# A change to a kernel

A Trainium2 kernel in raw Bass. Each change is traced through the code before it is run; then its result is given, and at the end why.

## The inputs

From the reference program:

~~~python
D_MODEL = 2048
BATCH = 1
SEQ = 512
DEPTH = 2
DEC_BATCH = 8
DEC_SEQ = 4
PAST_LEN = 512
PAGE_SIZE = 128
F32 = jnp.float32
GROUP_W = D_MODEL // 4
RET_HEADS = 4
RET_DV = GROUP_W // RET_HEADS
RET_DK = RET_DV // 2
RET_CHUNK = 128
SB_HEADS = 4
SB_HD = GROUP_W // SB_HEADS
SB_BLOCK = 128
DSA_HEADS = 4
DSA_HD = GROUP_W // DSA_HEADS
IDX_HEADS = 8
IDX_HD = 64
DSA_TOPK_MAX = 256
DSA_BLOCK = 128
DSA_CACHE_W = 2 * DSA_HD + IDX_HD
RW_HD = 64
RW_HEADS = GROUP_W // RW_HD
RW_DECAY_LORA = 96
RW_A_LORA = 96
SHIFT_W = 3 * GROUP_W + RW_DECAY_LORA + RW_A_LORA
RW_LN_EPS = 64e-5
NORM_EPS = 1e-6
ROPE_BASE = 10000.0
IN_COLS = sum(n for _, n in COL_SIZES)
kernel_name = 'hybrid_ret_sb_dsa_rwkv7_step'
_drawn_inputs = setup_inputs
def setup_inputs(seed: int = 0) -> dict:
    key = jax.random.key(seed)
    ks = jax.random.split(key, 24)
    n_pages = PAST_LEN // PAGE_SIZE
    n_used = DEC_BATCH * n_pages
    n_pool = n_used + max(1, n_used // 4)
    nrm = lambda k, s, sc: sc * jax.random.normal(k, s, F32)
    x_prompt = nrm(ks[0], (BATCH, SEQ, D_MODEL), 1.0)
    x_sample = nrm(ks[1], (DEC_BATCH, DEC_SEQ, D_MODEL), 1.0)
    cache_sb_kv = nrm(ks[2], (DEPTH, n_pool, PAGE_SIZE, 2, SB_HEADS, SB_HD), 1.0)
    cache_dsa = nrm(ks[3], (DEPTH, n_pool, PAGE_SIZE, DSA_CACHE_W), 1.0)
    state_ret = nrm(ks[4], (DEPTH, DEC_BATCH, RET_HEADS, RET_DK, RET_DV), 0.5)
    state_wkv = nrm(ks[5], (DEPTH, DEC_BATCH, RW_HEADS, RW_HD, RW_HD), 0.3)
    state_shift = nrm(ks[6], (DEPTH, DEC_BATCH, SHIFT_W), 1.0)
    page_table = jax.random.permutation(ks[7], n_pool)[:n_used].reshape(DEC_BATCH, n_pages).astype(jnp.int32)
    norm_g = 1.0 + nrm(ks[8], (DEPTH, D_MODEL), 0.02)
    w_in = nrm(ks[9], (DEPTH, D_MODEL, IN_COLS), D_MODEL ** -0.5)
    shift_mu = jax.random.uniform(ks[10], (DEPTH, SHIFT_W), F32)
    rw_w0 = jax.random.uniform(ks[11], (DEPTH, GROUP_W), F32, -3.0, 0.0)
    rw_w2 = nrm(ks[12], (DEPTH, RW_DECAY_LORA, GROUP_W), 0.5 * RW_DECAY_LORA ** -0.5)
    rw_a0 = nrm(ks[13], (DEPTH, GROUP_W), 0.1)
    rw_a2 = nrm(ks[14], (DEPTH, RW_A_LORA, GROUP_W), 0.5 * RW_A_LORA ** -0.5)
    rw_kk = 0.85 + nrm(ks[15], (DEPTH, GROUP_W), 0.05)
    rw_ka = 1.0 + nrm(ks[16], (DEPTH, GROUP_W), 0.05)
    rw_rk = nrm(ks[17], (DEPTH, RW_HEADS, RW_HD), 0.1)
    rw_lnx_w = 1.0 + nrm(ks[18], (DEPTH, GROUP_W), 0.02)
    rw_lnx_b = nrm(ks[19], (DEPTH, GROUP_W), 0.01)
    w_out = nrm(ks[20], (DEPTH, D_MODEL, D_MODEL), D_MODEL ** -0.5)
    final_g = 1.0 + nrm(ks[21], (D_MODEL,), 0.02)
    return {'x_prompt': x_prompt, 'x_sample': x_sample, 'cache_sb_kv': cache_sb_kv, 'cache_dsa': cache_dsa,
            'state_ret': state_ret, 'state_wkv': state_wkv, 'state_shift': state_shift, 'page_table': page_table,
            'norm_g': norm_g, 'w_in': w_in, 'shift_mu': shift_mu, 'rw_w0': rw_w0, 'rw_w2': rw_w2,
            'rw_a0': rw_a0, 'rw_a2': rw_a2, 'rw_kk': rw_kk, 'rw_ka': rw_ka, 'rw_rk': rw_rk,
            'rw_lnx_w': rw_lnx_w, 'rw_lnx_b': rw_lnx_b, 'w_out': w_out, 'final_g': final_g}
def setup_inputs(seed=0):
    import zlib
    import numpy as np
    out = dict(_drawn_inputs(seed))
    spreads = {}
    factors = {'rw_kk': 3.144, 'rw_lnx_w': 6.727, 'rw_lnx_b': 24.228, 'final_g': 7.618}
    for name, (base, spread) in spreads.items():
        noise = np.random.default_rng([zlib.crc32(name.encode()), seed]).standard_normal(out[name].shape)
        drawn = base * np.exp(spread * noise) if base else spread * noise
        out[name] = jnp.asarray(drawn.astype(out[name].dtype))
    for name, factor in factors.items():
        out[name] = (out[name] * factor).astype(out[name].dtype)
    return out
~~~

## The kernel

This version passes the check below. Parts that the changes do not touch are left out, as marked.

~~~python
from contextlib import ExitStack, contextmanager
from itertools import chain
import numpy as np
import concourse.bass as bass
from concourse import mybir
F32 = mybir.dt.float32
F32R = mybir.dt.float32r
I32 = mybir.dt.int32
ALU = mybir.AluOpType
ACT = mybir.ActivationFunctionType
AX = mybir.AxisListType
P = 128
# ... lines 13 to 16 left out
NB = 8
# ... lines 18 to 22 left out
PAST = 512
PAGES = PAST // P
POOL = 40
# ... lines 26 to 51 left out
    at, parts = {}, []
# ... lines 53 to 56 left out
        at[name] = (sum(x.shape[1] for x in parts), a.shape[1])
# ... lines 58 to 125 left out
class Loads:
    def __init__(self, engine, sem):
        self.engine, self.sem, self.n = engine, sem, 0
    def __call__(self, out, in_):
        self.n += 16
        self.engine.dma_start(out, in_).then_inc(self.sem, 16)
    def wait(self):
        self.engine.wait_ge(self.sem, self.n)
# ... lines 134 to 246 left out
        count = [0] * RAW
# ... lines 248 to 416 left out
        for (before, own), program in zip(self.marks, programs):
# ... lines 418 to 431 left out
LAST = 10 ** 6
# ... lines 433 to 435 left out
def front(nc, k, l):
    with ExitStack() as ctx:
# ... lines 438 to 459 left out
        w_l = k.w_in[bass.ds(l, 1)].rearrange("a (k p) c -> p (a k) c", p=P)
# ... lines 461 to 465 left out
        after = k.front.index(mixers[0].cleared) + 1
# ... lines 467 to 521 left out
class Normalized:
# ... lines 523 to 525 left out
    def sp(self, sp):
        k = self.k
        sp.dma_start(k.prm[:, :], k.prm_spill[bass.ds(self.l, 1)].rearrange("a p n -> (a p) n")).then_inc(self.prm_arrived, 16)
# ... lines 529 to 563 left out
class Output:
    def __init__(self, k, l, take, bank):
# ... lines 566 to 572 left out
        w_l = k.w_out[bass.ds(l, 1)].rearrange("a (k p) c -> p (a k) c", p=P)
# ... lines 574 to 617 left out
def load_parameters(nc, k):
    with ExitStack() as ctx:
# ... lines 620 to 622 left out
        loaded, cleared, stored = k.signals[:3]
        with stage(nc, k.signals) as block:
# ... lines 625 to 628 left out
            def _(sp):
                sp.wait_ge(cleared, 1)
                load = Loads(sp, loaded)
# ... lines 632 to 648 left out
        with stage(nc, k.signals) as block:
            @block.sync
            def _(sp):
                store = Loads(sp, stored)
                for l in range(DEPTH):
                    store(k.prm_spill[l], columns[:, PRM_ROWS * l:PRM_ROWS * l + PRM_ROWS])
                store.wait()
def x_rows(k):
    return k.x_spill.rearrange("p (k t) -> p k t", t=NT)
def store_x(nc, k):
    stored, *rest = k.signals
    with ExitStack() as ctx:
        _, ps = scope(nc, ctx)
        squares = Squares(k, iter(rest), ps("first_sums", [P, 2, 512]))
        with stage(nc, k.signals) as block:
            @block.sync
            def _(sp):
                store = Loads(sp, stored)
                store(x_rows(k), k.xT[:, :, :])
                store.wait()
# ... lines 669 to 680 left out
def store_y(nc, k):
    with ExitStack() as ctx:
# ... lines 683 to 701 left out
        with stage(nc, k.signals) as block:
            @block.sync
            def _(sp):
                store = Loads(sp, moved)
                store(k.y_prompt.rearrange("b (a p) d -> p (b a) d", p=P), y[:, 0:QB, :])
                store(k.y_sample.rearrange("b t d -> (b t) d"), y[0:NS, QB, :])
                store.wait()
# ... lines 709 to 712 left out
class Retention:
    def __init__(self, k, l, take, stream, bank, left):
# ... lines 715 to 718 left out
        self.loaded, self.stored, self.spread, self.advanced = (next(take) for _ in range(4))
        self.squared, self.summed, self.logged, self.powered, self.cleared = (next(take) for _ in range(5))
        at = 8 * NT
        self.ft = k.R0[:, 0:at].rearrange("p (s t) -> p s t", t=NT)
# ... lines 723 to 734 left out
        k, ft, bank = self.k, self.ft, self.bank
# ... lines 736 to 875 left out
        k, ft, bank = self.k, self.ft, self.bank
# ... lines 877 to 912 left out
                g = bank[64 * r:64 * r + 64, 2, 256 * j + P * r:256 * j + P * r + P]
                if c == 0:
                    last = dve.tensor_copy(s, g)
                else:
                    last = dve.scalar_tensor_tensor(s, s, float(np.exp(P * LOG_G[h])), g, ALU.mult, ALU.add)
            last.then_inc(self.carried, 1)
            yield
        dve.wait_ge(self.scored, QB + 1)
        dve.tensor_tensor(self.att_s, bank[0:NS, 0:2, 0:2 * NS], k.c("ret_mask_s")[0:NS].rearrange("p (r c) -> p r c", r=2), ALU.mult).then_inc(self.masked, 1)
        yield
        yield
        dve.wait_ge(self.made, QB + 1)
        dve.wait_ge(self.loaded, 16 * 2 * NB)
        for h in range(4):
            r = h % 2
            dve.wait_ge(self.grown, QB + h + 1)
            for q in range(2):
                s = self.state_s[64 * r:64 * r + 64, 4 * q:4 * q + 4, h // 2, :]
                last = dve.scalar_tensor_tensor(s, s, float(np.exp(DS * LOG_G[h])),
                                                bank[64 * r:64 * r + 64, 2 + q, :].rearrange("p (s e) -> p s e", e=P), ALU.mult, ALU.add)
            last.then_inc(self.advanced, 1)
            yield
        for i in range(4):
            yield
            dve.wait_ge(self.powered, i + 1)
            dve.tensor_tensor(k.mix[:, i, :], k.mix[:, i, :], self.sq[:, i, :], ALU.mult)
        yield
        meet(dve, self.left, 1)
    def pool(self, pool):
        k, ft = self.k, self.ft
        pool.wait_ge(self.stream.ready, KT)
        pool.memset(self.state, 0.0).then_inc(self.cleared, 1)
        pool.memset(self.qdz, 0.0).then_inc(self.cleared, 1)
        for i in range(4):
            pool.wait_ge(self.swapped, i + 1)
            pool.tensor_tensor(ft[:, i, :], ft[:, i, :], k.c("cosT"), ALU.mult).then_inc(self.cosined, 1)
        pool.wait_ge(self.rotated, 2)
        pool.wait_ge(self.cleared, 2)
        dec, dec_s = k.c("qdecT").rearrange("p (j t) -> p j t", j=2), k.c("qdecT_s").rearrange("p (j t) -> p j t", j=2)
        for j in range(2):
            if j:
                pool.wait_ge(self.decayed, 3)
            pool.tensor_tensor(self.qd[:, j, 0:NP].rearrange("p (c t) -> p c t", t=P), ft[:, j, 0:NP].rearrange("p (c t) -> p c t", t=P),
                               dec[:, j, :].unsqueeze(1).to_broadcast([P, QB, P]), ALU.mult).then_inc(self.decayed, 1)
            for r in range(2):
                half = slice(64 * r, 64 * r + 64)
                pool.wait_ge(self.decayed, 3 * j + 1 + r)
                pool.tensor_tensor(self.qdz[half, r, j, :].rearrange("p (s t) -> p s t", t=DS), ft[half, j, NP:NT].rearrange("p (s t) -> p s t", t=DS),
                                   dec_s[half, j, :].unsqueeze(1).to_broadcast([64, NB, DS]), ALU.mult).then_inc(self.decayed, 1)
        pool.wait_ge(self.values, TT)
        pool.wait_ge(self.rotated, 4)
        pool.wait_ge(self.decayed, 6)
        for h in range(4):
            if h >= 2:
                pool.wait_ge(self.grown, QB + h - 1)
            pool.tensor_tensor(self.vx[:, h % 2], self.v[0:NS, QB, P * h:P * h + P].unsqueeze(1).to_broadcast([NS, NB, P]),
                               k.c("seq_of")[0:NS].unsqueeze(2).to_broadcast([NS, NB, P]), ALU.mult).then_inc(self.spread, 1)
        meet(pool, self.left, 1)
        yield
    def sp(self, sp):
        k, l = self.k, self.l
        load, store = Loads(sp, self.loaded), Loads(sp, self.stored)
        sp.wait_ge(self.stream.ready, KT)
# ... lines 976 to 989 stand in the diff
    def __init__(self, k, l, take, stream, bank, left):
        self.k, self.l, self.stream, self.bank, self.left = k, l, stream, bank, left
        self.turned_v, self.turned_s, self.rowed_v, self.rowed_s, self.stored = (next(take) for _ in range(5))
        self.scored, self.lowered, self.sized, self.shrunk, self.opened, self.stepped, self.logged = (next(take) for _ in range(7))
        self.weighted, self.summed_up, self.exped, self.own, self.applied, self.kept = (next(take) for _ in range(6))
        self.paged, self.turned, self.copied_v, self.copied_s, self.matched = (next(take) for _ in range(5))
        self.missed, self.summed, self.added, self.left_over, self.consumed = (next(take) for _ in range(5))
        self.loaded = [next(take) for _ in range(RING_P)]
        self.ft = k.R1[:, 0:12 * NT].rearrange("p (s t) -> p s t", t=NT)
        self.kv = k.R0[:, 0:5120].rearrange("p (a c) -> p a c", c=1024)
        self.logs = k.R0[:, 5120:7680].rearrange("p (x n) -> p x n", x=2)
        self.miss = k.R0[:, 7680:10240].rearrange("p (x n) -> p x n", x=2)
        self.pages = k.R0[:, 0:4096].rearrange("p (a x) -> p a x", x=512)
        self.keys = k.R0[:, 5120:7168].rearrange("p (x h t) -> p x h t", x=4, h=4)
        self.logs_s, self.miss_s, self.low_s = (k.R0[:, 7168 + 640 * i:7808 + 640 * i].rearrange("p (g c) -> p g c", g=5) for i in range(3))
        self.cache = k.cache_sb_kv.rearrange("l n t u h d -> (l n) t u (h d)")
        self.starts = [sum(NP - P * c for c in range(b)) for b in range(QB + 1)]
    def blk(self, t, h, b, lo=0, hi=None):
        return t[:, h % 2, self.starts[b] + lo:(self.starts[b + 1] if hi is None else self.starts[b] + hi)]
    def z_samples(self):
        return (self.bank[:, 2, :].rearrange("p (g c) -> p g c", g=4), self.bank[0:NS, 3, 0:P])
    def paged_and_new(self, t):
        return (t[:, 0:4, :], t[0:NS, 4, :])
    def pe(self, pe):
        k, ft, bank, kv = self.k, self.ft, self.bank, self.kv
        self.stream.tile_kept(pe, 19)
        for n in range(2 * TT):
            a, u = divmod(n, 2)
            rows, cols = tokens(a)
            if n >= 4:
                pe.wait_ge(self.rowed_v if n % 2 == 0 else self.rowed_s, n // 2 - 1)
            for s in range(4):
                last = pe.transpose(bank[0:rows, n % 4, P * s:P * s + P], ft[:, 4 + 4 * u + s, cols], k.c("ident"))
            last.then_inc(self.turned_v if n % 2 == 0 else self.turned_s, 1)
            yield 3
        def score(h, b):
            u = QB * h + b
            if u >= 2:
                pe.wait_ge(self.lowered, u - 1)
            pe.matmul(bank[:, u % 2, 0:NP - P * b], ft[:, 4 + h, P * b:P * b + P], ft[:, h, P * b:NP], start=True, stop=True).then_inc(self.scored, 1)
        def after(h, b):
            u = QB * h + b
            if u >= 1:
                pe.wait_ge(self.summed_up, u)
            out = bank[:, 2, :]
            last = pe.matmul(out[:, 0:NP - P * b], k.c("later"), self.blk(self.miss, h, b), start=True, stop=(b == QB - 1))
            for c in range(b + 1, QB):
                last = pe.matmul(out[:, P * (c - b):NP - P * b], k.c("ones"), self.blk(self.miss, h, c), start=False, stop=(c == QB - 1))
            last.then_inc(self.weighted, 1)
        pe.wait_ge(self.rowed_v, TT)
        pe.wait_ge(self.rowed_s, TT)
        for b in range(QB + 1):
            if b < QB:
                score(0, b)
            yield 4
        for h in range(4):
            pe.wait_ge(self.logged, QB * (h + 1))
            for b in range(QB + 1):
                if b < QB:
                    after(h, b)
                    if h + 1 < 4:
                        score(h + 1, b)
# ... lines 1052 to 1064 left out
        for u in range(NB * PAGES + 1):
            if u < NB * PAGES:
# ... lines 1067 to 1069 left out
                for h in range(4):
                    last = pe.transpose(bank[:, u % 2, P * h:P * h + P], self.pages[:, u % RING_P, P * h:P * h + P], k.c("ident"))
                last.then_inc(self.turned, 1)
            if u >= 1:
                s, p = divmod(u - 1, PAGES)
# ... lines 1075 to 1085 left out
        for p in range(PAGES):
            out = bank[:, 0, P * p:P * p + P]
            pe.matmul(out, k.c("later"), self.miss_s[:, p, :], start=True, stop=False)
            for q in range(p + 1, PAGES):
# ... lines 1090 to 1097 left out
        for u in range(NB * PAGES):
            s, p = divmod(u, PAGES)
            w = NB * PAGES + u
            pe.wait_ge(self.loaded[w % RING_P], 16 * (w // RING_P + 1))
            for h in range(4):
                col = NS * h + DS * s
                last = pe.matmul(bank[:, 3, col:col + DS], self.pages[:, w % RING_P, P * h:P * h + P], self.logs_s[:, p, col:col + DS],
                                 start=False, stop=(p == PAGES - 1), skip_group_check=True)
# ... lines 1106 to 1110 left out
    def act(self, act):
# ... lines 1112 to 1150 left out
        for u in range(NB * PAGES + 1):
            if u < NB * PAGES and u % 2:
# ... lines 1153 to 1170 left out
        yield LAST
        act.wait_ge(self.consumed, NB * PAGES)
        act.copy(k.mix[:, 0:4, NP:NT], bank[:, 3, 0:P].rearrange("p (h t) -> p h t", h=4)).then_inc(self.kept, 1)
        meet(act, self.left, 2)
    def dve(self, dve):
# ... lines 1176 to 1189 left out
            dve.tensor_tensor(g[:, 0:P], g[:, 0:P], k.c("before"), ALU.mult).then_inc(self.logged, 1)
# ... lines 1191 to 1217 left out
        for u in range(NB * PAGES + 1):
            if u < NB * PAGES and u % 2 == 0:
# ... lines 1220 to 1224 left out
        dve.wait_ge(self.matched, NB * PAGES)
# ... lines 1226 to 1241 left out
        paged, new = self.paged_and_new(self.logs_s)
        dve.tensor_tensor(paged, paged, bank[:, 0, :].rearrange("p (g c) -> p g c", g=4), ALU.add).then_inc(self.added, 1)
# ... lines 1244 to 1247 left out
        yield LAST
# ... lines 1249 to 1256 left out
                last = pool.tensor_tensor(w, w, k.c("before"), ALU.mult)
# ... lines 1258 to 1260 left out
    def sp(self, sp):
        k, l = self.k, self.l
        store = Loads(sp, self.stored)
        def load_page(w):
            u, which = w % (NB * PAGES), w // (NB * PAGES)
            if RING_P <= w < NB * PAGES + RING_P:
                sp.wait_ge(self.turned, w - RING_P + 1)
            elif w >= RING_P:
                sp.wait_ge(self.consumed, w - NB * PAGES - RING_P + 1)
            page = sp.value_load(k.pages[0:1, u:u + 1], min_val=0, max_val=POOL - 1)
            sp.dma_start(self.pages[:, w % RING_P, :], self.cache[bass.ds(l * POOL + page, 1), :, which].rearrange("a t x -> (a t) x")).then_inc(self.loaded[w % RING_P], 16)
# ... lines 1272 to 1274 left out
        for a in range(QB):
            store(k.p_sb[bass.ds(l, 1), 0, a * P:a * P + P].rearrange("a t u h d -> (a t) (u h d)"), self.kv[:, a, :])
        store(k.s_sb[bass.ds(l, 1)].rearrange("a n t u h d -> (a n t) (u h d)"), self.kv[0:NS, QB, :])
        yield QB + 1 + 4 * (QB + 2)
        sp.wait_ge(self.applied, 4)
        store.wait()
        for w in range(RING_P):
            load_page(w)
        for u in range(NB * PAGES + 1):
            yield
            if u < NB * PAGES:
                load_page(RING_P + u)
        yield 2
        for u in range(0, NB * PAGES, 2):
            if u >= 2:
                for w in range(NB * PAGES + RING_P + u - 2, NB * PAGES + RING_P + u):
                    if w < 2 * NB * PAGES:
# ... lines 1292 to 1295 left out
RING_P = 2 * PAGES
# ... lines 1297 to 1302 left out
class Sparse:
    def __init__(self, k, l, take, stream, bank, left):
        self.k, self.l, self.stream, self.bank, self.left = k, l, stream, bank, left
        self.turned_in, self.rowed_v, self.rowed_s, self.weighed, self.stored, self.wv_stored, self.wv_loaded = (next(take) for _ in range(7))
# ... lines 1307 to 1309 left out
        self.paged, self.copied_v, self.copied_s, self.related, self.rectified_s, self.scored, self.finished = (next(take) for _ in range(7))
        self.turned_p, self.copied_p, self.applied_p, self.valued = (next(take) for _ in range(4))
        self.loaded = [next(take) for _ in range(RING_C)]
        self.cleared = next(take)
        self.ft = k.R2[:, 0:12 * NT].rearrange("p (s t) -> p s t", t=NT)
# ... lines 1315 to 1325 left out
        self.pages = k.R1[:, 3976:3976 + 384 * RING_C].rearrange("p (x c) -> p x c", c=384)
# ... lines 1327 to 1336 left out
        self.cache = k.cache_dsa.rearrange("l n t w -> (l n) t w")
    def pe(self, pe):
        k, ft, bank, tm = self.k, self.ft, self.bank, self.tm
# ... lines 1340 to 1351 left out
        def index(q, h):
            u, w, r = 8 * q + h, P * (q + 1), h % 2
            if u >= 1:
                pe.wait_ge(self.rectified, u)
            pe.matmul(bank[:, 0, 0:w], ft[64 * r:64 * r + 64, 7 + h // 2, P * q:P * q + P], ft[64 * r:64 * r + 64, 6, 0:w],
                      start=True, stop=True).then_inc(self.multiplied, 1)
        def attend(q, h):
            u, w = 4 * q + h, P * (q + 1)
            if h < 4:
                if u >= 1:
                    pe.wait_ge(self.biased, u)
                pe.matmul(bank[:, 1, 0:w], ft[:, h, P * q:P * q + P], ft[:, 4, 0:w], start=True, stop=True).then_inc(self.looked, 1)
            if h >= 2:
                v = u - 2
                pe.wait_ge(self.normed, v + 1)
                if v >= 1:
                    pe.wait_ge(self.copied, v)
                for b in range(q + 1):
                    last = pe.transpose(bank[:, 2, P * b:P * b + P], self.prob[:, v % 2, P * b:P * b + P], k.c("ident"))
                last.then_inc(self.turned, 1)
        def apply(q, h):
            v = 4 * q + h - 2
            if h >= 2:
                pe.wait_ge(self.copied, v + 1)
                if v >= 1:
                    pe.wait_ge(self.kept, v)
                for b in range(q + 1):
                    last = pe.matmul(bank[:, 3, 0:P], tm[:, b, P:2 * P], self.probT[:, v % 2, P * b:P * b + P], start=(b == 0), stop=(b == q))
                last.then_inc(self.applied, 1)
        for h in range(8):
            index(0, h)
            yield 3
        for q in range(1, QB + 1):
            for h in range(8 if q < QB else 0):
                index(q, h)
                yield 3 if q == 1 else 2
            for h in range(6):
                attend(q - 1, h)
                yield (1, 2, 2, 2)[q - 1]
                apply(q - 1, h)
                yield (1, 3, 3, 3)[q - 1]
        pe.wait_ge(self.cleared, 3 + 3 * NB)
        pe.wait_ge(self.kept, 16)
        for s in range(NB):
            last = pe.matmul(bank[0:NS, 0, NS * s:NS * s + NS], self.iq[:, s].rearrange("p r j t -> p (r j t)"), ft[:, 6, NP:NT], start=True, stop=True)
        last.then_inc(self.related_n, 1)
        pe.matmul(bank[:, 1, 0:NS], self.qn, ft[:, 4, NP:NT], start=True, stop=True).then_inc(self.looked_n, 1)
        yield 3
        pe.wait_ge(self.arranged, 1)
        pe.wait_ge(self.rectified_n, 1)
        for s in range(NB):
            last = pe.matmul(bank[:, 0, 256:256 + NS], self.wx[:, s, :], self.rel_n[:, NS * s:NS * s + NS], start=(s == 0), stop=(s == NB - 1))
        last.then_inc(self.scored_n, 1)
        pe.wait_ge(self.kept_n, 2)
        for s in range(NB):
            if s >= 1:
                pe.wait_ge(self.rectified_s, s)
            for p in range(PAGES):
                g = PAGES * s + p
                pe.wait_ge(self.loaded[g % RING_C], 32 * (g // RING_C + 1))
                if p == 0 and s >= 1:
                    pe.wait_ge(self.copied_s, s)
                pe.transpose(bank[:, 0, P * p:P * p + P], self.pages[:, g % RING_C, 0:P], k.c("ident"))
# ... lines 1415 to 1421 stand in the diff
            pe.matmul(bank[:, 3, :], self.qs[:, s].rearrange("p h c -> p (h c)"), self.keys[:, s % 2, :], start=(s == 0), stop=(s == NB - 1))
            yield 1
            pe.wait_ge(self.rectified_s, s + 1)
# ... lines 1425 to 1431 stand in the diff
        for g in range(4):
            pe.transpose(bank[:, 0, P * g:P * g + P], self.logit[:, P * g:P * g + P], k.c("ident"))
        pe.transpose(bank[0:NS, 1, 0:P], self.logit[:, PAST:PAST + NS], k.c("ident")).then_inc(self.turned_p, 1)
        yield 2
        pe.wait_ge(self.copied_p, 2)
        pe.matmul(bank[:, 2, 0:P], tm[0:NS, QB, P:2 * P], self.probT_s[0:NS, 4, :], start=True, stop=False, skip_group_check=True)
        pe.wait_ge(self.valued, 16 * PAGES * NB)
        mine = lambda t, s: t.rearrange("p (h c) -> p h c", h=4)[:, :, DS * s:DS * s + DS]
        for s in range(NB):
            for p in range(PAGES):
                last = pe.matmul(mine(bank[:, 2, 0:P], s), ft[:, s, P * p:P * p + P], mine(self.probT_s[:, p, :], s), start=False, stop=(p == PAGES - 1), skip_group_check=True)
            if s == NB - 1:
                last.then_inc(self.applied_p, 1)
            yield 1
        meet(pe, self.left, 3)
    def act(self, act):
        k, ft, bank = self.k, self.ft, self.bank
        for a in range(TT):
            if a % 2:
                act.wait_ge(self.turned_in, a + 1)
                act.copy(self.tm[:, a, :], bank[:, a % 4, 0:328]).then_inc(self.rowed_s, 1)
            yield
        def rectify(q, h):
            u, w = 8 * q + h, P * (q + 1)
            act.wait_ge(self.multiplied, u + 1)
            if u >= 2:
                act.wait_ge(self.added, u - 1)
            act.activation(self.rel[:, u % 2, 0:w], bank[:, 0, 0:w], ACT.Relu, scale=0.125).then_inc(self.rectified, 1)
        for h in range(8):
            rectify(0, h)
            yield
        for q in range(1, QB + 1):
            for h in range(8 if q < QB else 0):
                rectify(q, h)
                yield
            w = P * q
            for h in range(6):
                u = 4 * (q - 1) + h
                if h < 4:
                    act.wait_ge(self.biased, u + 1)
                    act.activation(self.prob[:, u % 2, 0:w], self.prob[:, u % 2, 0:w], ACT.Exp, bias=self.small[:, u % 2, 0:1],
                                   accum_out=self.small[:, u % 2, 1:2]).then_inc(self.exped, 1)
                if h >= 2:
                    v = u - 2
                    act.wait_ge(self.turned, v + 1)
                    if v >= 2:
                        act.wait_ge(self.applied, v - 1)
                    act.copy(self.probT[:, v % 2, 0:w], bank[:, 2, 0:w]).then_inc(self.copied, 1)
                yield
                if h >= 2:
                    if v == 0:
                        act.wait_ge(self.stream.spilled, 32)
                    act.wait_ge(self.applied, v + 1)
                    act.copy(k.mix[:, h - 2, w - P:w], bank[:, 3, 0:P]).then_inc(self.kept, 1)
                yield
        act.wait_ge(self.related_n, 1)
        act.activation(self.rel_n, bank[0:NS, 0, 0:NB * NS], ACT.Relu, scale=0.125).then_inc(self.rectified_n, 1)
        yield
        for s in range(NB):
            yield
            act.wait_ge(self.paged, PAGES * (s + 1))
            if s >= 2:
                act.wait_ge(self.related, s - 1)
            act.copy(self.ikeys[:, s % 2, :], bank[:, 1, :]).then_inc(self.copied_s, 1)
            yield
            act.wait_ge(self.related, s + 1)
            if s >= 2:
                act.wait_ge(self.scored, s - 1)
            act.activation(self.rel_s[:, s % 2, :], bank[0:NS, 0, :], ACT.Relu, scale=0.125).then_inc(self.rectified_s, 1)
# ... lines 1501 to 1507 stand in the diff
        act.wait_ge(self.applied_p, 1)
        act.copy(k.mix[:, 0:4, NP:NT], bank[:, 2, 0:P].rearrange("p (h t) -> p h t", h=4)).then_inc(self.kept, 1)
        meet(act, self.left, 3)
    def dve(self, dve):
        k, ft, bank, tm, score, work = self.k, self.ft, self.bank, self.tm, self.score, self.work
        step = Steps(dve, self.own)
        for a in range(TT):
            n, _ = tokens(a)
            if a % 2 == 0:
                dve.wait_ge(self.turned_in, a + 1)
                dve.tensor_copy(tm[0:n, a, :], bank[0:n, a % 4, 0:328]).then_inc(self.rowed_v, 1)
            yield
        dve.wait_ge(self.rowed_v, 3)
        dve.wait_ge(self.rowed_s, 2)
        dve.tensor_scalar(tm[:, 0:QB, 320:328], tm[:, 0:QB, 320:328], 8 ** -0.5, None, ALU.mult).then_inc(self.weighed, 1)
        dve.tensor_scalar(tm[0:NS, QB, 320:328], tm[0:NS, QB, 320:328], 8 ** -0.5, None, ALU.mult).then_inc(self.weighed, 1)
        dve.wait_ge(self.weighed, 2)
        def add(q, h):
            u, w = 8 * q + h, P * (q + 1)
            s, g = score[:, 0:w], tm[:, q, 320 + h:321 + h]
            dve.wait_ge(self.rectified, u + 1)
            if h == 0:
                last = dve.tensor_scalar(s, self.rel[:, u % 2, 0:w], g, None, ALU.mult)
            else:
                last = dve.scalar_tensor_tensor(s, self.rel[:, u % 2, 0:w], g, s, ALU.mult, ALU.add)
            last.then_inc(self.added, 1)
            dve.wait_ge(self.added, u + 1)
        def bias(q, h):
            u, w = 4 * q + h, P * (q + 1)
            p, m = self.prob[:, u % 2, 0:w], self.small[:, u % 2, 0:1]
            dve.wait_ge(self.looked, u + 1)
            if u >= 2:
                dve.wait_ge(self.turned, u - 1)
            step.then(dve.scalar_tensor_tensor(p, bank[:, 1, 0:w], SB_SCALE, self.neg[:, q % 2, 0:w], ALU.mult, ALU.add))
            dve.tensor_reduce(m, p, AX.X, ALU.max, negate=True).then_inc(self.biased, 1)
        def normalize(q, h):
            v, w = 4 * q + h, P * (q + 1)
            dve.wait_ge(self.exped, v + 1)
            step.then(dve.reciprocal(self.small[:, v % 2, 2:3], self.small[:, v % 2, 1:2]))
            dve.tensor_scalar(self.prob[:, v % 2, 0:w], self.prob[:, v % 2, 0:w], self.small[:, v % 2, 2:3], None, ALU.mult).then_inc(self.normed, 1)
        step.then(dve.tensor_copy(self.neg[:, 0, 0:P], k.c("dsa_neg")))
        for h in range(8):
            add(0, h)
            yield
        for q in range(1, QB + 1):
            w = P * min(q + 1, QB)
            s = score[:, 0:w]
            for h in range(8 if q < QB else 0):
                add(q, h)
                yield
            if q < QB:
                step.then(dve.tensor_tensor(score[:, P * q:w], score[:, P * q:w], k.c("dsa_neg"), ALU.add))
            for h in range(6):
                if h < 4:
                    bias(q - 1, h)
                if q < QB and h < 5:
                    take_top(dve, step, 3 * h + 3, self.top[:, 0, :], s, work[:, 0:w], first=3 * h)
                if q < QB and h == 5:
                    take_top(dve, step, TOPK // 8, self.top[:, 0, :], s, work[:, 0:w], first=15)
                yield
                if h < 4:
                    normalize(q - 1, h)
                if q < QB and h == 5:
                    n = self.neg[:, q % 2, 0:w]
                    step.then(dve.tensor_tensor(n, work[:, 0:w], s, ALU.is_equal))
                    step.then(dve.tensor_scalar(n, n, NEG, None, ALU.mult))
                yield
        dve.wait_ge(self.looked_n, 1)
        dve.tensor_scalar(self.logit[:, PAST:NT], bank[:, 1, 0:NS], SB_SCALE, None, ALU.mult).then_inc(self.kept_n, 1)
        yield
        dve.wait_ge(self.scored_n, 1)
        dve.tensor_tensor(score[:, PAST:NT], bank[:, 0, 256:256 + NS], k.c("dsa_neg_s"), ALU.add).then_inc(self.kept_n, 1)
        for s in range(NB):
            yield
            dve.wait_ge(self.paged, PAGES * (s + 1))
            if s >= 2:
                dve.wait_ge(self.scored, s - 1)
            dve.tensor_copy(self.keys[:, s % 2, :], bank[:, 0, :]).then_inc(self.copied_v, 1)
            yield
            yield
        dve.wait_ge(self.scored, NB)
        dve.wait_ge(self.kept_n, 2)
        step.then(dve.tensor_copy(score[:, 0:PAST], bank[:, 2, :]))
        yield
        PAD = 7
        W = PAST + NS
        work_s, top = self.work_s, self.top
        for r in range(16):
            take_top(dve, step, r + 1, top[:, 0, :], score[:, 0:W], work_s[:, 0:W], first=r)
            yield
        assert TOPK_S // 8 == 16
        step.then(dve.max(top[:, 0, :], work_s[:, 0:W]))
        dve.memset(top[:, 1, 0:PAD], -NEG)
        step(dve.memset(work_s[:, W:W + PAD], -NEG))
        step.then(dve.tensor_copy(top[:, 1, PAD:8], top[:, 0, 0:1]))
        step.then(dve.match_replace(work_s, top[:, 1, :], work_s, NEG))
        step.then(dve.tensor_tensor(work_s[:, 0:W], work_s[:, 0:W], score[:, 0:W], ALU.is_equal))
        dve.wait_ge(self.finished, 1)
        step.then(dve.scalar_tensor_tensor(self.logit, work_s[:, 0:W], NEG, self.logit, ALU.mult, ALU.add))
        dve.tensor_reduce(self.small[:, 0, 0:1], self.logit, AX.X, ALU.max, negate=True).then_inc(self.biased, 1)
        yield
        dve.wait_ge(self.exped, 17)
        step.then(dve.reciprocal(self.small[:, 0, 2:3], self.small[:, 0, 1:2]))
        dve.tensor_scalar(self.logit, self.logit, self.small[:, 0, 2:3], None, ALU.mult).then_inc(self.normed, 1)
        yield
        dve.wait_ge(self.turned_p, 1)
        dve.tensor_copy(self.probT_s[:, 0:4, :], bank[:, 0, :].rearrange("p (g c) -> p g c", g=4)).then_inc(self.copied_p, 1)
        dve.tensor_copy(self.probT_s[0:NS, 4, :], bank[0:NS, 1, 0:P]).then_inc(self.copied_p, 1)
        yield LAST
        meet(dve, self.left, 3)
    def pool(self, pool):
        k, ft = self.k, self.ft
        self.stream.tile_kept(pool, 35)
        step = Steps(pool, self.cleared)
        step(pool.memset(self.iq, 0.0))
        step.then(pool.memset(self.qs, 0.0))
        for s in range(NB):
            tok = slice(NP + DS * s, NP + DS * s + DS)
            for r in range(2):
                step.then(pool.tensor_copy(self.iq[64 * r:64 * r + 64, s, r, :, :], ft[64 * r:64 * r + 64, 7:11, tok]))
            step.then(pool.tensor_copy(self.qs[:, s, :, DS * s:DS * s + DS], ft[:, 0:4, tok]))
        step.then(pool.tensor_copy(self.qn.rearrange("p (h t) -> p h t", h=4), ft[:, 0:4, NP:NT]))
        pool.wait_ge(self.wx_loaded, 16)
        pool.wait_ge(self.wv_loaded, 16 * 8)
        pool.tensor_tensor(self.wx, self.wx, self.wv.unsqueeze(2).to_broadcast([NS, NB, P]), ALU.mult).then_inc(self.arranged, 1)
        meet(pool, self.left, 3)
# ... lines 1634 to 1640 stand in the diff
        store(k.s_dsa[bass.ds(l, 1)].rearrange("a n t w -> (a n t) w"), self.tm[0:NS, QB, 0:DSA_W])
        sp.dma_start(k.sample_w, self.tm[0:NS, QB, 320:328]).then_inc(self.wv_stored, 16)
        yield 8
        sp.wait_ge(self.wv_stored, 16)
        load = Loads(sp, self.wv_loaded)
        for r in range(2):
            for j in range(4):
                load(self.wv[16 * r + 4 * j:16 * r + 4 * j + 4, :], k.sample_w.rearrange("(s t) h -> h t s", t=DS)[2 * j + r])
        def load_page(g):
            slot = g % RING_C
            if g >= RING_C:
                sp.wait_ge(self.paged, g - RING_C + 1)
            page = sp.value_load(k.pages[0:1, g:g + 1], min_val=0, max_val=POOL - 1)
            rows = self.cache[bass.ds(l * POOL + page, 1)].rearrange("a t w -> (a t) w")
            sp.dma_start(self.pages[:, slot, 0:DSA_W], rows).then_inc(self.loaded[slot], 16)
            sp.dma_start(self.pages[:, slot, DSA_W:DSA_W + 64], rows[:, 2 * P:DSA_W]).then_inc(self.loaded[slot], 16)
        yield 3 * 8 + 3 * 12
        sp.wait_ge(self.added, 32)
        sp.wait_ge(self.biased, 13)
        sp.dma_start(self.wx.rearrange("p s c -> p (s c)"), k.consts[0:NS, SPREAD:SPREAD + NB * P]).then_inc(self.wx_loaded, 16)
        yield 11
        sp.wait_ge(self.biased, 16)
        for g in range(RING_C):
            load_page(g)
        yield
        sp.wait_ge(self.looked, 16)
        sp.wait_ge(self.applied, 16)
        g = RING_C
        for s in range(NB):
            yield
            while g < min(RING_C + PAGES * s + 2, NB * PAGES):
                load_page(g)
                g += 1
            yield
            while g < min(RING_C + PAGES * s + 4, NB * PAGES):
# ... lines 1676 to 1684 stand in the diff
R_SLOT, WL_SLOT, K_SLOT, V_SLOT, AL_SLOT, RG_SLOT = 0, 4, 5, 9, 13, 14
SHIFT_RUNS = ((0, 4, P, 0), (4, 1, LORA, 512), (5, 4, P, 608), (9, 4, P, 1120), (13, 1, LORA, 1632))
HALF = 32
KK_SCALE = 2.0 ** 20
DECAY = -float(np.exp(-0.5))
class TokenMix:
    def __init__(self, k, l, take, stream, bank, left):
        self.k, self.l, self.stream, self.bank, self.left = k, l, stream, bank, left
        self.loaded, self.lora_loaded, self.stored, self.turned, self.rowed_a, self.rowed_v, self.headed = (next(take) for _ in range(7))
        self.differed, self.shifted, self.negated, self.doubled, self.opened, self.logged, self.halved = (next(take) for _ in range(7))
        self.multiplied, self.exped, self.raised, self.logs, self.bent = (next(take) for _ in range(5))
        self.stepped, self.squared, self.bonused, self.summed, self.bounded, self.rooted, self.inverted, self.advanced = (next(take) for _ in range(8))
        self.masked, self.scanned, self.less, self.ahead, self.down, self.up, self.scaled, self.signed = (next(take) for _ in range(8))
        self.first = k.small_d[:, 0:112].rearrange("p (s n) -> p s n", n=NB)
        self.minus = k.small_d[:, 112:120]
        early = k.late_d
        self.rows = early[0:NB, 0:SHIFT_W]
        self.last = early[0:NB + 1, SHIFT_W:2 * SHIFT_W]
        self.diff = early[:, 2 * SHIFT_W:2 * SHIFT_W + 4 * NT].rearrange("p (s t) -> p s t", t=NT)
        self.lora = k.lora
        self.lam = k.both[:, 16 * NT:16 * NT + 3072].rearrange("p (x y j t) -> p x y j t", x=2, y=3, j=4)
        self.ft = k.ft
        self.order = [4, 13, 5, 6, 7, 8, 0, 1, 2, 3, 9, 10, 11, 12]
        self.width = {s: (LORA if s in (WL_SLOT, AL_SLOT) else P) for s in range(14)}
        self.column = {slot + i: col + w * i for slot, count, w, col in SHIFT_RUNS for i in range(count)}
    def halves(self, u):
        return self.bank[:, 2 * (u % 2):2 * (u % 2) + 2, 0:HALF_N]
    def in_halves(self, t):
        return t.rearrange("p (c t) -> p c t", c=2)
    def pe(self, pe):
        k, ft, bank = self.k, self.ft, self.bank
        self.stream.tile_kept(pe, 53)
        for n, slots in enumerate((range(0, 4), range(4, 8), range(8, 12), range(12, 14))):
            at = 0
            for s in slots:
                w = self.width[s]
                last = pe.transpose(bank[0:NB + 1, n, at:at + w], ft[0:w, s, NP - 1:NT:DS], k.c("ident")[0:w, 0:w])
                at += w
            last.then_inc(self.turned, 1)
        yield 5
        pe.wait_ge(self.loaded, 16)
        pe.wait_ge(self.rowed_v, 1)
        for s in range(14):
            w = self.width[s]
            last = pe.transpose(bank[0:w, 0, NB * s:NB * s + NB], self.rows[:, self.column[s]:self.column[s] + w], k.c("ident")[0:NB, 0:NB])
        last.then_inc(self.turned, 1)
        yield 5
        pe.wait_ge(self.rowed_a, 2)
        pe.wait_ge(self.rowed_v, 2)
        yield 5
        yield 5
        for u in range(8):
            if u == 0:
                pe.wait_ge(self.lora_loaded, 32)
                pe.wait_ge(self.headed, 1)
            if u < 2:
                pe.wait_ge(self.halved if u == 0 else self.shifted, 1 if u == 0 else 2)
            if u >= 2:
                pe.wait_ge(self.exped, u - 1)
            x = ft[0:LORA, (WL_SLOT, AL_SLOT)[u % 2], :]
            w = self.lora[:, u % 2, P * (u // 2):P * (u // 2) + P]
            for c in range(2):
                last = pe.matmul(bank[:, 2 * (u % 2) + c, 0:HALF_N], w, x[:, HALF_N * c:HALF_N * c + HALF_N], start=True, stop=True)
# ... lines 1748 to 1764 left out
    def act(self, act):
        k, ft, bank = self.k, self.ft, self.bank
        for n, (at, w) in ((1, (512, 480)), (3, (1504, 224))):
# ... lines 1768 to 1807 left out
        yield LAST
        meet(act, self.left, 4)
    def dve(self, dve):
        k, ft, bank = self.k, self.ft, self.bank
        for n, (at, w) in ((0, (0, 512)), (2, (992, 512))):
# ... lines 1813 to 1818 left out
        for slot, count, w, _ in SHIFT_RUNS:
# ... lines 1820 to 1868 left out
        dve.wait_ge(self.stored, 32)
# ... lines 1870 to 1897 left out
        yield LAST
# ... lines 1899 to 1937 left out
    def sp(self, sp):
        k, l = self.k, self.l
        sp.dma_start(k.chunk_in, k.consts[:, KEPT:KEPT + 2 * C]).then_inc(self.masked, 16)
        sp.dma_start(self.rows, k.state_shift[bass.ds(l, 1)].rearrange("a n w -> (a n) w")).then_inc(self.loaded, 16)
        sp.dma_start(self.lora[:, 0, :], k.rw_w2[bass.ds(l, 1)].rearrange("a r c -> (a r) c")).then_inc(self.lora_loaded, 16)
        sp.dma_start(self.lora[:, 1, :], k.rw_a2[bass.ds(l, 1)].rearrange("a r c -> (a r) c")).then_inc(self.lora_loaded, 16)
# ... lines 1944 to 1946 left out
        sp.dma_start(k.p_shift[bass.ds(l, 1)].rearrange("a n w -> (a n) w"), self.last[0:1, :]).then_inc(self.stored, 16)
        sp.dma_start(k.s_shift[bass.ds(l, 1)].rearrange("a n w -> (a n) w"), self.last[1:NB + 1, :]).then_inc(self.stored, 16)
        yield LAST
        sp.wait_ge(self.stored, 32)
        meet(sp, self.left, 4)
def place_d(k):
    at = lambda i, n: k.both[:, i * NT:(i + n) * NT].rearrange("p (i t) -> p i t", t=NT)
# ... lines 1954 to 1964 left out
class DeltaRule:
    def __init__(self, k, l, take, sb, bank):
# ... lines 1967 to 1969 left out
        self.loaded, self.stored, self.returned, self.saved, self.chosen, self.summed_y, self.mix_came = (next(take) for _ in range(7))
# ... lines 1971 to 1987 left out
        ft = k.ft
# ... lines 1989 to 2150 left out
        for it in range(ITER):
# ... lines 2152 to 2248 left out
        for it in range(ITER):
# ... lines 2250 to 2355 left out
        for it in range(ITER):
# ... lines 2357 to 2409 left out
    def sp(self, sp):
        k, l, samples = self.k, self.l, self.samples
        load, back, store = Loads(sp, self.loaded), Loads(sp, self.returned), Loads(sp, self.stored)
        for g in range(3):
            sp.dma_start(k.mix_back[:, 4 * g:4 * g + 4, :], mix_rows(k)[g]).then_inc(self.mix_came, 16)
        load(samples.state[:, :, :], k.state_wkv[bass.ds(l, 1)].rearrange("a s h (b i) j -> (a s h b) i j", b=2))
        sp.wait_ge(self.kept["rows"], 6)
        rows = Loads(sp, self.saved)
        for at, part in self.row_parts:
# ... lines 2419 to 2429 left out
        store(k.s_wkv[bass.ds(l, 1)].rearrange("a s h (b i) j -> (a s h b) i j", b=2), samples.state[:, :, :])
        sp.wait_ge(self.kept["final"], 1)
        for h in range(H8):
            r = h % 2
            store(k.p_wkv[bass.ds(l, 1), 0, h].rearrange("a i j -> (a i) j"), self.turned[C * r:C * r + C, h // 2, :])
        for u in range(RAW, RING + RAW):
            self.output.stream.load(sp, u)
        store.wait()
# ... lines 2438 to 2512 left out
def build(nc, tensors):
    k = Core(tensors)
    with ExitStack() as ctx, nc.allow_non_contiguous_dma(reason="rows of a few values"):
        sb, _ = scope(nc, ctx)
        k.signals = [ctx.enter_context(nc.semaphore(f"signal_{i}")) for i in range(16)]
# ... lines 2518 to 2521 left out
        k.pages = sb("pages", [1, NB * PAGES], I32)
# ... lines 2523 to 2527 left out
        k.ft = k.R0[:, 0:SLOTS * NT].rearrange("p (s t) -> p s t", t=NT)
# ... lines 2529 to 2539 left out
        with ExitStack() as own:
            sb2, _ = scope(nc, own)
            rows = sb2("x_in_rows", [P, TT, D])
            with stage(nc, k.signals) as block:
                @block.sync
                def _(sp):
                    load = Loads(sp, arrived)
                    load(k.table[:, :], k.consts[:, 0:KEPT])
                    load(k.pages[:, :], k.page_table.rearrange("a b -> (a b)").unsqueeze(0))
                    load.wait()
                @block.scalar
                def _(act):
                    load = Loads(act, arrived_x)
# ... lines 2553 to 2585 left out
~~~

## The check

Each version is built for the chip and then run in the instruction-level simulator with its race detector on. The run must end, and the outputs must be finite and agree with the reference within bounds. A version can fail by a data race, a semaphore race, a deadlock, NaN or inf, wrong values, a read of memory that it has not written, or a refusal by the build. The simulator fills memory that was never written with NaN and refuses most reads of bytes that still belong to an earlier tile.

## Change 1, to the kernel above

~~~diff
--- before.py
+++ after.py
@@ -976,14 +976,16 @@
         for s in range(NB):
             for par in range(2):
                 load(self.state_s[64 * par:64 * par + 64, s, :, :], k.state_ret[bass.ds(l, 1), s].rearrange("a (j b) d e -> a b d j e", b=2)[0, par])
-        yield LAST
+        yield 22
         sp.wait_ge(self.carried, QB)
         for h in range(4):
             r, j = h % 2, h // 2
             store(k.p_ret[bass.ds(l, 1), 0, h].rearrange("a d e -> (a d) e"), self.state[64 * r:64 * r + 64, j, r, :])
+        yield 6
         sp.wait_ge(self.advanced, 4)
         for h in range(4):
             store(k.s_ret[bass.ds(l, 1), :, h].rearrange("a s d e -> (a d) s e"), self.state_s[64 * (h % 2):64 * (h % 2) + 64, :, h // 2, :])
+        yield LAST
         store.wait()
         meet(sp, self.left, 1)
 class StickBreaking:
@@ -1415,7 +1417,7 @@
                 pe.transpose(bank[:, 1, P * p:P * p + P], self.pages[:, g % RING_C, 256:384], k.c("ident")).then_inc(self.paged, 1)
                 if p == 1:
                     yield 1
-            yield 2
+            yield 1
             pe.wait_ge(self.copied_v, s + 1)
             pe.wait_ge(self.copied_s, s + 1)
             pe.matmul(bank[0:NS, 0, :], self.iq[:, s].rearrange("p r j t -> p (r j t)"), self.ikeys[:, s % 2, :], start=True, stop=True).then_inc(self.related, 1)
@@ -1425,7 +1427,7 @@
             pe.matmul(bank[:, 2, :], self.wx[:, s, :], self.rel_s[:, s % 2, :], start=(s == 0), stop=(s == NB - 1)).then_inc(self.scored, 1)
         yield 2
         for _ in range(16):
-            yield 1
+            yield 2
         yield 2
         yield 2
         pe.wait_ge(self.normed, 17)
@@ -1501,7 +1503,13 @@
             yield
         act.wait_ge(self.scored, NB)
         act.activation(self.logit[:, 0:PAST], bank[:, 3, :], ACT.Copy, scale=SB_SCALE).then_inc(self.finished, 1)
-        yield 1 + 16
+        yield
+        valued = Loads(act, self.valued)
+        for u in range(NB * PAGES):
+            page = act.value_load(k.pages[0:1, u:u + 1], min_val=0, max_val=POOL - 1)
+            valued(self.ft[:, u // PAGES, P * (u % PAGES):P * (u % PAGES) + P], self.cache[bass.ds(self.l * POOL + page, 1)].rearrange("a t w -> (a t) w")[:, P:2 * P])
+            if u % 2:
+                yield
         act.wait_ge(self.biased, 17)
         act.activation(self.logit, self.logit, ACT.Exp, bias=self.small[:, 0, 0:1], accum_out=self.small[:, 0, 1:2]).then_inc(self.exped, 1)
         yield LAST
@@ -1634,7 +1642,7 @@
         yield
     def sp(self, sp):
         k, l = self.k, self.l
-        store, valued = Loads(sp, self.stored), Loads(sp, self.valued)
+        store = Loads(sp, self.stored)
         yield TT
         sp.wait_ge(self.weighed, 2)
         store(k.p_dsa[bass.ds(l, 1), 0].rearrange("a (n p) w -> p (a n) w", p=P), self.tm[:, 0:QB, 0:DSA_W])
@@ -1676,9 +1684,6 @@
                 load_page(g)
                 g += 1
             yield
-        for u in range(NB * PAGES):
-            page = sp.value_load(k.pages[0:1, u:u + 1], min_val=0, max_val=POOL - 1)
-            valued(self.ft[:, u // PAGES, P * (u % PAGES):P * (u % PAGES) + P], self.cache[bass.ds(l * POOL + page, 1)].rearrange("a t w -> (a t) w")[:, P:2 * P])
         store.wait()
         yield LAST
         meet(sp, self.left, 3)
~~~

### Trace

**1. Hunks, in order.**
- Retention.sp: `yield LAST` becomes `yield 22`. A `yield 6` is added before the `advanced` wait and a `yield LAST` before `store.wait()`. It touches `carried`, `advanced`, `stored`, `state`, `state_s`.
- Sparse.pe, sample loop: `yield 2` becomes `yield 1`, 8 trips.
- Sparse.pe, ranking phase: `yield 1` becomes `yield 2`, 16 trips.
- Sparse.act: `yield 1 + 16` becomes one `yield`, then 32 value loads and DMAs into `ft` slots 0..7, counted on `valued`, with a yield after each odd u.
- Sparse.sp: the `valued` counter and the 32 DMAs go away.

**2. Retention.sp, the `carried` wait.** Can `sp.wait_ge(self.carried, QB)` be reached with too few increments? DVE increments once per chunk c through `last.then_inc(self.carried, 1)`. With QB = 4 (NP 512, P 128) the count ends at 4, and both waits keep the same value as before. Only the place in the sp queue changes. Sp can now block earlier, ahead of whatever other programs put on sp, weight loads possibly among them. A deadlock would need `carried` to depend on something issued later on sp. The earlier part of DVE's program, which fixes the step of the last `carried`, is left out, so the 22 cannot be counted in full.

**3. Retention.sp, the `yield 6`.** The distance is countable. On DVE, call the step of the last chunk t. The `yield` after it gives t+1, where `masked` is incremented. Two yields give t+3, where `advanced` for h=0 is emitted. One yield per head puts h=3 at t+6. Sp sits at its wait at 22 and then at 28, which is exactly the six steps. The pair is consistent with t = 22 or less, so each sp wait is emitted no earlier than the step of its last increment.

**4. Retention.sp, the data.** Can the state change under a store in flight? The last write to `state` is the c = 3 pass, whose last instruction raises `carried` to 4. The later DVE lines write `att_s`, `state_s` and `k.mix`. The pool's memset of `state` happened before any carry. `state_s` is written last by h = 3, which raises `advanced` to 4, and the stores follow that wait. The count is 4 + 4 stores, and `store.wait()` asks for all 128 before `meet(sp, self.left, 1)`. Reuse of those bytes after the mixer therefore still follows the completions. Closed.

**5. Meaning of the PE yields.** Does 2→1 shift PE against the other engines by a step? Per sample, PE has three yields (in the p loop at p == 1, after the p loop, after the keys matmul). Act has three `yield`s per s and so has DVE. So one PE yield stands against one step whatever its number, and the number appears to be how much other PE work is let in; the scheduler itself is left out. Likewise 16 `yield 2` on PE stand against 16 `take_top` yields on DVE. On that reading no step moves. The amount of other PE work in Sparse's own yields changes by −8 and then +16, net +8; TokenMix's `tile_kept(pe, 53)` is then met no later than before.

**6. Data dependence on those yields.** The waits around them are untouched: `copied_v` and `copied_s` at s+1 before the `iq` matmul, `rectified_s` at s+1 before `wx`, `normed` at 17 before the transposes. Each is a semaphore, so fewer fillers cannot expose a read. Whether filler tiles brought forward by eight meet a full ring rests on left-out stream code; the Trainium skill does not say.

**7. Sparse.act, step count.** One yield plus 32/2 = 16 yields gives 17, the old `1 + 16`. So `biased` at 17 is awaited at the same step.

**8. Sparse.act, what the DMAs overwrite.** u = 0 goes to slot 0 columns 0:128, u = 13 to slot 3 columns 128:256, u = 31 to slot 7 columns 384:512. All are prompt columns of slots 0..7. Who still reads them? `attend` reads slots 0..3 and 4; `index` reads slot 6 and slots 7..10; the initial transposes read `ft` too. All these PE instructions precede the sample loop on PE. The Trainium skill's TensorE page states that matmuls start and complete in program order. Act has waited `scored` at NB = 8, incremented by PE's eighth `wx` matmul, later than every one of those reads. The old place on sp stood behind `applied` at 16, so the new order is at least as strong.

Sample columns 512:544, read by the pool copies and by the `ft[:, 6, NP:NT]` matmuls, do not overlap. Closed by `act.wait_ge(self.scored, NB)`.

**9. Earlier writers of those slots.** The projection's writes were awaited by PE through its waits before the matmuls read `ft`; act's wait follows PE. Act's own `exp` touches `logit` and `small`, whose printed uses beside live page data do not depend on when these DMAs are issued, except for placement in left-out lines; no DMA target byte changed from the passing code.

**10. Counting `valued`.** 32 DMAs at 16 give 512; PE waits `16 * PAGES * NB` = 512. The DMA page warns that intermediate counts say nothing of which bytes landed; only the full total is awaited here, so several DMAs on one semaphore are safe. The sole incrementer is now act; sp's counter is gone and no other wait used it. Sp's `store` remains defined before `store.wait()`.

**11. Names and operands.** `self.l`, `self.cache` and `self.ft` are set in `Sparse.__init__`. `k.pages` is written in `build` by sp and awaited by `load.wait()` in an earlier stage, so act's `value_load` reads written bytes. Act is an HWDGE issuer, and `build` already starts DMAs on it. The shape is [128, 128] fp32 on both sides, no cast; columns 128:256 of a 320-wide row, as before. Is `l` usable on act? If it is a loop register, act needs it too; the loop in `build` is left out, and nothing printed restricts it to sp.

**12. Deadlock through act.** The 32 DMAs carry no wait after `scored`, so act proceeds to `biased` at 17, which DVE reaches after `finished`, already incremented before the loads. PE's `valued` wait comes after `copied_p`, long after act issued them. No cycle. Sp's queue only gets lighter.

**13. Weighing.** The riskiest new access is act's DMA over `ft` slots 0..7, closed by `act.wait_ge(self.scored, NB)`. The residual risk is a hang from the earlier `carried` wait on sp or from shifted stream fillers, and a refusal over `l` on act; all rest on unseen lines, while the countable distances (6, 17, 512) agree. The forecast is that it passes.

Verdict before the run: it passes the check (chance of passing: 83 in 100).

### Result

The version passed the check. It also gave the right result on a Trainium2 chip.

## Why change 1 passed

A near version failed with a semaphore race:

~~~text
SemaphoreRace: Pool (I-12631) drains, which waits for semaphore $231 front_115 to reach 1024, the software DGE's count for the DMAs it queued on it, but the semaphore is at 512 after being decremented or cleared without a dma_reset: on hardware Pool is still waiting (dma_reset the semaphore before clearing it).
~~~

From that version to this one:

~~~diff
--- before.py
+++ after.py
@@ -977,12 +977,14 @@
             for par in range(2):
                 load(self.state_s[64 * par:64 * par + 64, s, :, :], k.state_ret[bass.ds(l, 1), s].rearrange("a (j b) d e -> a b d j e", b=2)[0, par])
-        yield LAST
+        yield 22
         sp.wait_ge(self.carried, QB)
         for h in range(4):
             r, j = h % 2, h // 2
             store(k.p_ret[bass.ds(l, 1), 0, h].rearrange("a d e -> (a d) e"), self.state[64 * r:64 * r + 64, j, r, :])
+        yield 6
         sp.wait_ge(self.advanced, 4)
         for h in range(4):
             store(k.s_ret[bass.ds(l, 1), :, h].rearrange("a s d e -> (a d) s e"), self.state_s[64 * (h % 2):64 * (h % 2) + 64, :, h // 2, :])
+        yield LAST
         store.wait()
         meet(sp, self.left, 1)
@@ -1502,5 +1504,11 @@
         act.wait_ge(self.scored, NB)
         act.activation(self.logit[:, 0:PAST], bank[:, 3, :], ACT.Copy, scale=SB_SCALE).then_inc(self.finished, 1)
-        yield 1 + 16
+        yield
+        valued = Loads(act, self.valued)
+        for u in range(NB * PAGES):
+            page = act.value_load(k.pages[0:1, u:u + 1], min_val=0, max_val=POOL - 1)
+            valued(self.ft[:, u // PAGES, P * (u % PAGES):P * (u % PAGES) + P], self.cache[bass.ds(self.l * POOL + page, 1)].rearrange("a t w -> (a t) w")[:, P:2 * P])
+            if u % 2:
+                yield
         act.wait_ge(self.biased, 17)
         act.activation(self.logit, self.logit, ACT.Exp, bias=self.small[:, 0, 0:1], accum_out=self.small[:, 0, 1:2]).then_inc(self.exped, 1)
@@ -1631,9 +1639,4 @@
         pool.wait_ge(self.wv_loaded, 16 * 8)
         pool.tensor_tensor(self.wx, self.wx, self.wv.unsqueeze(2).to_broadcast([NS, NB, P]), ALU.mult).then_inc(self.arranged, 1)
-        pool.wait_ge(self.paged, PAGES)
-        valued = Loads(pool, self.valued)
-        for u in range(NB * PAGES):
-            page = pool.value_load(k.pages[0:1, u:u + 1], min_val=0, max_val=POOL - 1)
-            valued(self.ft[:, u // PAGES, P * (u % PAGES):P * (u % PAGES) + P], self.cache[bass.ds(self.l * POOL + page, 1)].rearrange("a t w -> (a t) w")[:, P:2 * P])
         meet(pool, self.left, 3)
         yield
~~~

The most fragile point is which queue issues the 32 `valued` loads. The new `Loads(act, self.valued)` puts them on act, which the Trainium skill's DMA page classes as HWDGE. In the near version the same loop stood in the pool program as `Loads(pool, self.valued)`, so they were SWDGE.

One pass of the loop adds 32 × 16 = 512. The message has a Pool drain waiting for 1024, "the software DGE's count", while the semaphore holds 512 after being "decremented or cleared without a dma_reset". Likely `front_115` is `valued` and 1024 is two passes of 512, one for each of the DEPTH = 2 layers; the message names neither the loop nor the clearing line, and the clear and the drain are left out. The deciding rule comes from the message: the software DGE's count outlives a clear made without dma_reset. With no software-queued DMA on `valued`, no such count exists.

The loads are also safe where they now stand. `act.wait_ge(self.scored, NB)` places them behind the prompt-column reads of `ft`, and PE waits for the full total, `16 * PAGES * NB` = 512. Before the change sp issued the loop, which is HWDGE as well.

The trace in hindsight. The forecast was right. Step 8 decided it, with step 10's total of 512. The numbers recount: 256 for the state loads, six steps from `carried` to `advanced`, 17 act yields, 128 for the stores. Step 11 noted that act is an HWDGE issuer, but no step asked what a software queue would do to `valued` across a clear, which is what the near version fails on. Steps 2, 5, 6 and 9 rested on left-out lines; reading a yield's number as filler work was a guess. The result settles, for this build and run, the doubts about `l` on act, the earlier `carried` wait and the fillers.

To carry over. When a loop of DMAs moves to another engine, check whether it becomes software-queued and whether its semaphore is later cleared without a dma_reset, besides checking the reads and the awaited total.
